# A change to a kernel

A Trainium2 kernel in Tile. Each change is traced through the code before it is run; then its result is given, and at the end why.

## The inputs

From the reference program:

~~~python
D_MODEL = 2048
BATCH = 1
SEQ = 256
DEPTH = 1
CHUNK = 64
D_MIX = D_MODEL
D_MLSTM = D_MIX // 2
MLSTM_HEADS = 4
MLSTM_HEAD_DIM = D_MLSTM // MLSTM_HEADS
D_RGLRU = D_MIX - D_MLSTM
RG_BLOCKS = 8
RG_BLOCK_DIM = D_RGLRU // RG_BLOCKS
CONV_WIDTH = 4
RG_C = 8.0
D_FF = 5632
FFN_WEIGHT = 0.5
ALPHA = float((2 * DEPTH) ** 0.25)
BETA = float((8 * DEPTH) ** -0.25)
LN_EPS = 1e-5
N_SUBLAYERS = 3
IN_COLS = 4 * D_MLSTM + 2 * MLSTM_HEADS + 2 * D_RGLRU
kernel_name = "hybrid_mlstm_rglru_macaron_block"
_drawn_inputs = setup_inputs
def setup_inputs(seed: int = 0) -> dict:
    key = jax.random.key(seed)
    ks = jax.random.split(key, 24)
    nrm = jax.random.normal
    f32 = jnp.float32
    x = nrm(ks[0], (BATCH, SEQ, D_MODEL), f32)
    c = nrm(ks[1], (BATCH, D_MODEL), f32)
    w_ada = nrm(ks[2], (DEPTH, D_MODEL, N_SUBLAYERS * 3 * D_MODEL), f32) * D_MODEL ** -0.5
    b_ada = 0.01 * nrm(ks[3], (DEPTH, N_SUBLAYERS * 3 * D_MODEL), f32)
    ffn1_w13 = nrm(ks[4], (DEPTH, D_MODEL, 2 * D_FF), f32) * D_MODEL ** -0.5
    ffn1_w2 = nrm(ks[5], (DEPTH, D_FF, D_MODEL), f32) * (D_FF ** -0.5 * BETA)
    w_in = nrm(ks[6], (DEPTH, D_MODEL, IN_COLS), f32) * D_MODEL ** -0.5
    f_start = 4 * D_MLSTM + MLSTM_HEADS
    b_in = 0.01 * nrm(ks[7], (DEPTH, IN_COLS), f32)
    b_in = b_in.at[:, f_start:f_start + MLSTM_HEADS].add(
        jnp.linspace(3.0, 6.0, MLSTM_HEADS, dtype=f32))
    mlstm_norm_g = 1.0 + 0.02 * nrm(ks[8], (DEPTH, MLSTM_HEADS, MLSTM_HEAD_DIM), f32)
    rg_conv_w = nrm(ks[9], (DEPTH, CONV_WIDTH, D_RGLRU), f32) * CONV_WIDTH ** -0.5
    rg_conv_b = 0.01 * nrm(ks[10], (DEPTH, D_RGLRU), f32)
    rg_wa = nrm(ks[11], (DEPTH, RG_BLOCKS, RG_BLOCK_DIM, RG_BLOCK_DIM), f32) * RG_BLOCK_DIM ** -0.5
    rg_ba = 0.01 * nrm(ks[12], (DEPTH, D_RGLRU), f32)
    rg_wx = nrm(ks[13], (DEPTH, RG_BLOCKS, RG_BLOCK_DIM, RG_BLOCK_DIM), f32) * RG_BLOCK_DIM ** -0.5
    rg_bx = 0.01 * nrm(ks[14], (DEPTH, D_RGLRU), f32)
    a_pow = jax.random.uniform(ks[15], (DEPTH, D_RGLRU), f32, 0.9, 0.999)
    p = a_pow ** (1.0 / RG_C)
    rg_lambda = jnp.log(p) - jnp.log1p(-p)
    w_out = nrm(ks[16], (DEPTH, D_MIX, D_MODEL), f32) * (D_MIX ** -0.5 * BETA)
    ffn2_w13 = nrm(ks[17], (DEPTH, D_MODEL, 2 * D_FF), f32) * D_MODEL ** -0.5
    ffn2_w2 = nrm(ks[18], (DEPTH, D_FF, D_MODEL), f32) * (D_FF ** -0.5 * BETA)
    ln_g = 1.0 + 0.02 * nrm(ks[19], (DEPTH, N_SUBLAYERS, D_MODEL), f32)
    ln_b = 0.01 * nrm(ks[20], (DEPTH, N_SUBLAYERS, D_MODEL), f32)
    return {"x": x, "c": c, "w_ada": w_ada, "b_ada": b_ada,
            "ffn1_w13": ffn1_w13, "ffn1_w2": ffn1_w2,
            "w_in": w_in, "b_in": b_in, "mlstm_norm_g": mlstm_norm_g,
            "rg_conv_w": rg_conv_w, "rg_conv_b": rg_conv_b,
            "rg_wa": rg_wa, "rg_ba": rg_ba, "rg_wx": rg_wx, "rg_bx": rg_bx,
            "rg_lambda": rg_lambda, "w_out": w_out,
            "ffn2_w13": ffn2_w13, "ffn2_w2": ffn2_w2,
            "ln_g": ln_g, "ln_b": ln_b}
def setup_inputs(seed=0):
    import zlib
    import numpy as np
    out = dict(_drawn_inputs(seed))
    spreads = {}
    factors = {'b_ada': 4.294,
     'mlstm_norm_g': 8.0,
     'rg_conv_b': 8.0,
     'rg_ba': 8.0,
     'rg_bx': 8.0,
     'ln_b': 2.912}
    for name, (base, spread) in spreads.items():
        noise = np.random.default_rng([zlib.crc32(name.encode()), seed]).standard_normal(out[name].shape)
        drawn = base * np.exp(spread * noise) if base else spread * noise
        out[name] = __import__('jax').numpy.asarray(drawn.astype(out[name].dtype))
    for name, factor in factors.items():
        out[name] = (out[name] * factor).astype(out[name].dtype)
    return out
~~~

## The kernel

This version passes the check below. Parts that the changes do not touch are left out, as marked.

~~~python
from contextlib import ExitStack, contextmanager
from itertools import chain
import numpy as np
import concourse.bass as bass
import concourse.tile as tile
from concourse import mybir
from concourse._compat import with_exitstack
from concourse.masks import make_identity
F32 = mybir.dt.float32
F32R = mybir.dt.float32r
AF = mybir.ActivationFunctionType
ALU = mybir.AluOpType
P = 128
D = 2048
S = 256
KT = D // P
NT = S // P
DFF = 5632
NFF = DFF // P
H = 4
DH = 256
CW = 4
RG_C = 8.0
ALPHA = float(2.0 ** 0.25)
EPS = 1e-5
GRP = 8
STAGES = (3, 4, 4, 5)
RAMP = 24
KEPT = 3
EARLY = ((0, 0), (0, 1), (1, 0), (1, 1))
# ... lines 31 to 38 stand in the diff
    cst = ctx.enter_context(tc.tile_pool(name="cst", bufs=1))
    big = ctx.enter_context(tc.tile_pool(name="big", bufs=1))
    wp = ctx.enter_context(tc.tile_pool(name="wp", bufs=1))
    psp = ctx.enter_context(tc.tile_pool(name="psp", bufs=8, space=bass.MemoryType.PSUM))
    sm = ctx.enter_context(tc.tile_pool(name="sm", bufs=4))
    ph = ctx.enter_context(tc.tile_pool(name="ph", bufs=1))
    def slot(name, dtype=F32):
        return ph.tile([P, SLOT], dtype, tag="slot", bufs=6, name=name)
    def spare():
        return [slot(w, F32R)[:, 0:2048] for w in ("sh", "sl")]
    def bank(name):
        return psp.tile([P, 512], F32, tag="ps", name=name)
    wide = [False]
    n_raw = [1]
    def raw_tile(name):
        n_raw[0] += wide[0]
        if wide[0] and n_raw[0] % 3 == 0:
            return slot(name)[:, 0:D]
# ... lines 57 to 65 stand in the diff
        raw, name, into = tile
        hi, lo = into() if into else [wp.tile([P, 2048], F32R, tag=w, bufs=3, name=w[0] + name) for w in ("hi", "lo")]
        step = 512 if fine[0] else 2048
        cols = [slice(c, c + step) for c in range(0, 2048, step)]
        for w in cols:
            act.copy(cut(hi, w), like(raw[:, w], hi))
        for w in cols:
            low.tensor_sub(cut(lo, w), like(raw[:, w], lo), cut(hi, w).bitcast(F32))
        return hi, lo
    def load_w(src, name, into=None):
        return split(load(src, name, into), nc.scalar, nc.vector)
    def cut(t, w):
        return t[:, w] if len(t.shape) == 2 else t[:, w.start // P:w.stop // P, :]
    def like(ap, t):
        return ap if len(t.shape) == 2 else ap.rearrange("p (a b) -> p a b", b=P)
    class Pinned:
        def __init__(self, engine):
            self.engine = engine
            self.last = None
        def __getattr__(self, op):
            def issue(*args, **kw):
                self.last = getattr(self.engine, op)(*args, **kw)
                tc.keep_in_program_order(self.last)
                return self.last
            return issue
    V, A, G, T, Q = (Pinned(e) for e in (nc.vector, nc.scalar, nc.gpsimd, nc.tensor, nc.sync))
# ... lines 92 to 94 left out
    def behind():
        with ExitStack() as stack:
            for e in (V, A, G):
                stack.enter_context(tc.issue_after(e.last.ins))
            yield
    ident = cst.tile([P, P], F32, name="ident")
    make_identity(nc, ident)
    mhalf = cst.tile([P, 1], F32, name="mhalf")
    nc.gpsimd.memset(mhalf, -0.5)
    def rows_of(ps, col):
        for k in range(4):
            T.matmul(ps[:, k * P:(k + 1) * P], col[:, k:k + 1].to_broadcast([P, P]), ident, start=True, stop=True)
# ... lines 107 to 113 stand in the diff
    c_rows = [bank(f"pc{n}") for n in range(4)]
# ... lines 115 to 128 stand in the diff
        raw = raw_tile(f"ada{i}") if raw is None else raw
        base = badac[:, s, j, kt:kt + 1]
        cs = [slice(n * D // parts, (n + 1) * D // parts) for n in range(parts)]
        for c in cs:
            queue().dma_start(raw[:, c], a["w_ada"][i][:, c])
        for n, c in enumerate(cs):
            to = adac[:, s, j, kt:kt + 1] if n == parts - 1 else sc[:, n:n + 1]
            vec.tensor_tensor_reduce(raw[:, c], raw[:, c], scb[:, c], 1.0, base, ALU.mult, ALU.add, to)
            base = to
    def ada_until(s, j, kt):
        while any(key == (s, j, kt) for _, key in todo):
            ada_tile(V if wide[0] else nc.vector)
    def tick():
        credit[0] += credit[1]
        while todo and credit[0] >= 1.0:
            credit[0] -= 1.0
            ada_tile(V if wide[0] else nc.vector)
    def gate_rows(s, weight):
        ps = bank(f"adag{s}")
        nc.tensor.transpose(ps[0:KT, 0:P], adac[:, s, 2, :], ident)
# ... lines 149 to 155 stand in the diff
        r = sm.tile([P, 1], F32, tag="rs", name="rs" + name)
        nc.gpsimd.tensor_tensor(r, v, mhalf, op=ALU.pow)
        return r
    def modulate(s, ns, k0, k, act=nc.scalar, vec=nc.vector, kept=None):
        for kt in range(k0, k0 + k, 2):
            w = min(2, k0 + k - kt)
            ps = bank(f"tu{s}_{kt}")
            for j in range(w):
                for t in range(NT):
                    nc.tensor.transpose(ps[:, j * S + t * P:j * S + (t + 1) * P],
                                        ns[t][:, (kt + j) * P:(kt + j + 1) * P], ident)
            u = sm.tile([P, 2, S], F32, tag="u", bufs=2, name=f"u{s}_{kt}")
            if kept is not None:
# ... lines 169 to 173 left out
            cast = act.copy(uh[:, kt:kt + w, :], u[:, 0:w, :])
            end = vec.tensor_sub(ul[:, kt:kt + w, :], u[:, 0:w, :], uh[:, kt:kt + w, :].bitcast(F32))
        return cast, end
    def ln_rows(s):
        gb = []
        for w in ("ln_g", "ln_b"):
            r = raw_tile(f"{w}{s}")
            nc.sync.dma_start(r, a[w][s:s + 1, :].to_broadcast([P, D]))
            gb.append(r)
        return gb
    def both(k):
        return u2[:, k].rearrange("p w b -> p (w b)")
    def stat_u(ps, hl):
        hi, lo = hl
        for k in range(KT):
# ... lines 189 to 203 stand in the diff
        tk = slice(t * P, (t + 1) * P)
        o = like(ps, hi)
        for j in range(4):
            w = slice(j * 512, (j + 1) * 512)
            T.matmul(o, uh[:, 4 * k + j, tk], cut(hi, w), start=first and j == 0, stop=False)
            T.matmul(o, uh[:, 4 * k + j, tk], cut(lo, w), start=False, stop=False)
        between()
        if both:
            mov_low(ps, hl, k, t, last)
    def mov_low(ps, hl, k, t, last=False):
        o = like(ps, hl[0])
# ... lines 215 to 223 stand in the diff
    def rows(k):
        return lambda: [u2[:, i:i + 4].rearrange("p a w b -> p (a w b)") for i in (k, k + 4)]
    def residual(s, t, n, y, sts, add=None):
        c = slice(n * 512, (n + 1) * 512)
        g = sm.tile([P, 512], F32, tag="gy", bufs=2, name=f"gy{s}{t}{n}")
        nc.vector.tensor_mul(g, y, gate[:, c])
        (add or (nc.gpsimd if sts else nc.vector)).tensor_add(x[:, t, c], x[:, t, c], g)
        if sts:
            nc.vector.bn_stats(sts[t][:, n, :], x[:, t, c])
    def scale_x():
        for t in range(NT):
            A.mul(x[:, t, :], x[:, t, :], ALPHA)
    def rstd_in_order(var, nm, sign=1.0):
        v = sm.tile([P, 1], F32, tag="ve", name="ve" + nm)
        G.tensor_scalar(v, var, sign, EPS, op0=ALU.mult, op1=ALU.add)
        r = sm.tile([P, 1], F32, tag="rs", name="rs" + nm)
        G.tensor_tensor(r, v, mhalf, op=ALU.pow)
        return r
    def boundary(s, ps, hls, order, mm, sts, following, gated=False):
        cs = [slice(c, c + 512) for c in range(0, D, 512)]
        ready = ()
        if following:
            tiles, nm, ready, in_slots, fill, has_time, turn_at = following
            fw = {k: load(tiles[k], f"{nm}{k}", spare if k in in_slots else None) for k in ready}
# ... lines 248 to 253 left out
        def products(t):
            for n in order[t]:
                if (t, n) not in ps:
                    ps[t, n] = bank(f"tl{s}{t}{n}")
                end = mm(ps[t, n], t, n)
            return end
        def take(t, n):
            gy = ps[t, n]
            if not gated:
                gy = sm.tile([P, 512], F32, tag="gy", bufs=2, name=f"gy{s}{t}{n}")
# ... lines 264 to 277 left out
                diag = sm.tile([P, 512], F32, tag="gy", bufs=2, name=f"dm{s}{t}")[:, 0:P]
# ... lines 279 to 291 left out
                    junk = sm.tile([P, 512], F32, tag="gy" if t else "u", bufs=2, name=f"junk{s}{t}{n}")
# ... lines 293 to 328 left out
        def u_high(t, u, k, on_vector=False):
            to = uh[:, 4 * k:4 * k + 4, t * P:(t + 1) * P]
# ... lines 331 to 334 left out
        def u_low(t, u, k):
            tk = slice(t * P, (t + 1) * P)
# ... lines 337 to 340 left out
            return [wp.tile([P, 2048], F32R, tag=w, bufs=3, name=w[0] + name) for w in ("hi", "lo")]
        def high(raw, hl, i0=0, i1=4):
# ... lines 343 to 356 left out
        mrb, sums, tots = {}, {}, {}
# ... lines 358 to 365 left out
        end = products(1)
# ... lines 367 to 383 left out
        hl = {**fw, **{k: place(f"{nm}{k}") for k in late}}
# ... lines 385 to 441 left out
        for i, (ps, raw, k, j, first, last) in enumerate(whole):
# ... lines 443 to 471 left out
        if two:
            high(raw_of[late[1]], hl[late[1]], 2, 4)
            low(raw_of[late[1]], hl[late[1]])
        u_low(1, us[3], 3)
        mov_u(ps1, hl[3], 3, 1, False, True)
# ... lines 477 to 482 left out
        fine[0] = False
        nxt.append(([ps0, ps1], nps, more_hl, raws))
    def met(passed, src, nm):
        _, ps, hl, raws = passed
        pss = [ps, bank(f"{nm}b1")]
        alone = [k for k in range(4) if k not in raws]
        for k in range(4):
            if k:
                hl = split((raws[k], f"{nm}b{k}", None), nc.scalar, nc.vector) if k in raws else load_w(src[k], f"{nm}b{k}")
            if k in alone:
                mov_t(pss[0], hl, uh, ul, k * 4, 0, not raws and k == 0, k == alone[-1])
            mov_t(pss[1], hl, uh, ul, k * 4, 1, k == 0, k == 3)
# ... lines 495 to 524 stand in the diff
                swiglu(b, t, pg[t], pv[t])
        def swiglu(b, t, g, v):
            sg = sm.tile([P, 512], F32, tag="u", bufs=2, name=f"sg{s}{b}{t}")
            nc.scalar.activation(sg, g, AF.Silu)
            nc.vector.tensor_mul(sg, sg, v)
            to_turn.append((b, t, sg))
        def turn_one(end):
            if not to_turn:
                return
            b, t, sg = to_turn.pop(0)
            hth, htl = hts[4 * b // GRP]
            i = 4 * b % GRP
            tk = slice(t * P, (t + 1) * P)
            ps = bank(f"th{b}{t}")
            with tc.issue_after(end.ins):
                for j in range(4):
                    nc.tensor.transpose(ps[:, j * P:(j + 1) * P], sg[:, j * P:(j + 1) * P], ident)
            ps = ps.rearrange("p (a b) -> p a b", a=4)
            nc.scalar.copy(hth[:, i:i + 4, tk], ps)
            nc.vector.tensor_sub(htl[:, i:i + 4, tk], ps, hth[:, i:i + 4, tk].bitcast(F32))
            if to_make:
                swiglu(*to_make.pop(0))
        room = [r[:, 512 * i:512 * (i + 1)] for r in (*yacc, gate, x[:, 0, :], x[:, 1, :]) for i in range(4)]
        part = {}
# ... lines 549 to 552 left out
        def ramp(ns):
# ... lines 554 to 556 left out
            ns, turned, spent, rest = ns()
            for st, k in enumerate(STAGES):
                credit[:] = 0.0, RAMP_RATE[st]
                first, last = st == 0, st == len(STAGES) - 1
# ... lines 561 to 564 left out
                hls = {} if first else {0: ahead}
# ... lines 566 to 576 left out
                def products(b, p, pss, j0, j1, pe=nc.tensor):
                    order = [(t, j) for t in range(NT) for j in range(j0, j1)]
                    for t, j in order if b or p else sorted(order, key=lambda tj: tj[1]):
                        tk = slice(t * P, (t + 1) * P)
                        i = (2 * b + p) * k + j
                        hi, lo = tile_of(i // 4)
                        w = slice(i % 4 * 512, (i % 4 + 1) * 512)
                        go = j == 0 and (first or b != KEPT)
                        end = j == k - 1 and (last or b != KEPT)
# ... lines 586 to 589 left out
                if first:
# ... lines 591 to 608 left out
                    def whole(b, p, j):
                        i = 2 * b + p
                        for t in range(NT):
                            end = T.matmul(held[b, p][t], us[j // 2][:, j % 2, t * P:(t + 1) * P],
# ... lines 613 to 623 left out
                    for kt, spot in ((1, free), (2, None)):
# ... lines 625 to 629 left out
                        for g in EARLY:
                            end = whole(*g, kt)
# ... lines 632 to 634 left out
                for b in range(RAMP // 4):
                    for p in range(2):
# ... lines 637 to 647 left out
                        if (b, p) in held:
                            pss = held[b, p]
                        else:
                            pss = banks(b, p)
                            with ExitStack() as stack:
                                for m in made if b < 2 else ():
                                    stack.enter_context(tc.issue_after(m.ins))
                                if st == 1 and (b, p) == (0, 0):
                                    for j in range(k):
                                        for t in range(NT):
                                            end = nc.tensor.matmul(
                                                pss[t], unsplit[j][:, t * P:(t + 1) * P],
                                                ahead[0][:, j * 512:(j + 1) * 512], start=j == 0, stop=j == k - 1)
                                else:
                                    end = products(b, p, pss, 0, k)
                                for i in range(k if first else 0, 0 if last else min(3 * k, ((2 * b + p + 3) * k + 3) // 4)):
                                    tile_of(i)
                        if b != KEPT:
                            for t in range(NT):
                                if first:
                                    A.copy(part[b, p][t], pss[t])
                                else:
                                    (nc.vector if last else V).tensor_add(part[b, p][t], part[b, p][t], pss[t])
                        if first and b < 2 and p:
                            tile_of(4 + b)
                        turn_one(end)
                    if last and b < 4:
                        g, v = (kept if b == KEPT else {p: part[b, p] for p in range(2)}).values()
                        for t in range(NT):
                            swiglu(b, t, g[t], v[t])
                n_w += 3 * k
# ... lines 679 to 685 stand in the diff
                    nc.scalar.dma_start(rgp, a["rgp"])
                to_make.extend((b, t, part[b, 0][t], part[b, 1][t]) for b in (4, 5) for t in range(NT))
# ... lines 688 to 700 stand in the diff
            nk = len(grp) // 4
            for n in range(4):
                c = slice(n * 512, (n + 1) * 512)
                pss = [bank(f"py{gi}_{n}_{t}") for t in range(NT)]
                for k in range(nk):
                    kg = grp[0] // 4 + k
                    end = mov_w(pss, load_w(w2[kg * 4 + n], f"w2{s}_{kg}_{n}"), hth, htl, k * 4,
                                k == 0, k == nk - 1)
                    if n or k:
                        turn_one(end)
                for t in range(NT):
                    if gi == 0:
                        evac.append(nc.scalar.copy(yacc[t][:, c], pss[t]))
                    else:
                        nc.vector.tensor_add(yacc[t][:, c], yacc[t][:, c], pss[t])
        ps_last = {}
        def g2_kept(gi):
            hth, htl = hts[gi]
            for t in range(NT):
                for n in range(4):
                    ps_last[t, n] = bank(f"tl{s}{t}{n}")
            for n in range(4):
                for k in range(2):
                    hl = load_w(w2[(2 * gi + k) * 4 + n], f"w2{s}_{2 * gi + k}_{n}")
                    for t in range(NT):
# ... lines 726 to 789 stand in the diff
        fine[0] = True
# ... lines 791 to 796 stand in the diff
        nc.vector.tensor_scalar_add(q, z, 2.0)
        nc.vector.reciprocal(q, q)
        nc.vector.tensor_mul(z, z, q)
        nc.vector.tensor_mul(q, z, z)
        nc.vector.tensor_scalar_mul(dst, q, 1.0 / 17)
        for k in (15, 13, 11, 9, 7, 5, 3):
            nc.vector.scalar_tensor_tensor(dst, dst, 1.0 / k, q, op0=ALU.add, op1=ALU.mult)
        nc.vector.scalar_tensor_tensor(dst, dst, 1.0, z, op0=ALU.add, op1=ALU.mult)
        nc.vector.tensor_scalar_mul(dst, dst, 2.0)
# ... lines 806 to 809 left out
    def softplus_lambda():
        lam = rgp[:, 7, :]
        log1p_exp_neg(sp8, lam, spt[:, 2, :], spt[:, 3, :])
        nc.vector.tensor_scalar(spt[:, 4, :], lam, -1.0, 0.0, op0=ALU.mult, op1=ALU.max)
# ... lines 814 to 816 left out
    def mixer(following):
# ... lines 818 to 824 left out
        def proj(i0, n, dst, after=None):
# ... lines 826 to 833 left out
            r = sm.tile([P, 512], F32, tag="gy", bufs=2, name=name)
            nc.scalar.dma_start(r, src[:, c].to_broadcast([P, 512]))
            return r
        for n in range(2):
            c = slice(n * 512, (n + 1) * 512)
            w = [a["w_vo"][8 + n * 4 + k] for k in range(4)]
            if n == 0:
                passed = nxt.pop()
                pss = passed[0]
                credit[:] = -2.0, MIX_RATE
                og = slot("og")[:, 0:2048].rearrange("p (t d) -> p t d", t=NT)
            else:
                pss = met(passed, w, "o1")
# ... lines 847 to 856 left out
        hl = wp.tile([P, 2048], F32R, tag="hi", bufs=3, name="hif").rearrange("p (a b) -> p a b", b=P)
# ... lines 858 to 861 left out
        ig, fg, lf, z4, q4 = [ggt[0:4, i * S:(i + 1) * S] for i in range(5)]
# ... lines 863 to 1011 left out
        sts = new_stats(s)
        pss = {}
# ... lines 1014 to 1046 left out
        fine[0] = True
        order = ((2, 3, 0, 1), (2, 0, 3, 1))
        hls = {k: load_w(a["w_out"][k * 4 + 3], f"wo3{k}", {1: rows(8), 3: spare}.get(k)) for k in order[0]}
        def last(ps, t, n):
            for i, k in enumerate(order[t]):
                ah, al = (uh, ul) if k < 2 else (rh, rl)
                mov_t(ps, hls[k], ah, al, k % 2 * 4, t, i == 0, i == 3)
        boundary(s, {}, hls, ((3,), (3,)), last, sts, following)
    def start():
# ... lines 1056 to 1068 left out
        for t in range(NT):
# ... lines 1070 to 1075 left out
            nb = sm.tile([P, 1], F32, tag="nb", name=f"nbx{t}")
            if t == 0:
                V.tensor_scalar_add(badac[:, :, 1, :], badac[:, :, 1, :], 1.0)
# ... lines 1079 to 1082 left out
            mom.append((r, nb))
            c = slice(0, STAGES[0] * P)
            A.activation(n0[t][:, c], x[:, t, c], AF.Identity, bias=nb, scale=r)
            for j in range(STAGES[0]):
                T.transpose(turned[j][:, t * P:(t + 1) * P], n0[t][:, j * P:(j + 1) * P], ident)
            if t == 0:
                silu_rows()
            idle(spent[1], (13, 10)[t])
        def rest():
            c = slice(STAGES[0] * P, D)
            for t in range(NT):
                r, nb = mom[t]
                A.activation(n0[t][:, c], x[:, t, c], AF.Identity, bias=nb, scale=r)
        return n0, turned, spent, rest
    nxt = []
# ... lines 1098 to 1104 stand in the diff
    out += [(2, j, kt) for kt in range(KT) for j in range(2)] + [(2, 2, kt) for kt in range(KT)]
    return out
def _cols(w):
    k, n = w.shape
    return np.ascontiguousarray(w.reshape(k // P, P, n // P, P).transpose(2, 1, 0, 3)).reshape(n // P, P, k)
def _rows(w):
    k, n = w.shape
    return np.ascontiguousarray(w.reshape(k // 512, 4, P, n // 512, 512).transpose(0, 3, 2, 1, 4)).reshape(
        k // 512, n // 512, P, 2048)
def _chan(v):
    return np.ascontiguousarray(v.reshape(-1, P).T)
def _layout(x, c, w_ada, b_ada, ffn1_w13, ffn1_w2, w_in, b_in, mlstm_norm_g, rg_conv_w, rg_conv_b, rg_wa, rg_ba,
# ... lines 1117 to 1120 left out
    w = w_ada[0].reshape(D, 3, 3, KT, P).transpose(1, 2, 3, 4, 0)
    o["w_ada"] = np.stack([w[t] for t in _ada_tiles()])
    o["b_ada"] = _chan(b_ada[0])
    for i, (w13, w2) in enumerate(((ffn1_w13, ffn1_w2), (ffn2_w13, ffn2_w2)), 1):
        o[f"w13_{i}"] = np.concatenate([
            _rows(np.ascontiguousarray(w13[0][:, c + v:c + v + 512])).reshape(-1, P, 2048)
# ... lines 1127 to 1129 left out
    k0, tiles = 0, []
# ... lines 1131 to 1171 left out
~~~

## The check

Each version is built for the chip and then run in the instruction-level simulator with its race detector on. The run must end, and the outputs must be finite and agree with the reference within bounds. A version can fail by a data race, a semaphore race, a deadlock, NaN or inf, wrong values, a read of memory that it has not written, or a refusal by the build. The simulator fills memory that was never written with NaN and refuses most reads of bytes that still belong to an earlier tile. Tile gives a tile its slot at its first write; tiles of one tag take their slots in the order in which the code first writes them, while other ready work may be reordered; a deadlock over slots is found when the kernel is built.

## Change 1, to the kernel above

~~~diff
--- before.py
+++ after.py
@@ -31,8 +31,18 @@
 RAMP_RATE = (1.0, 0.8, 1.0, 0.6)
 FFN1_RATE = 0.88
 MIX_RATE = 0.5
-FFN2_RATE = 0.3
+FFN2_RATE = (0.8, 0.3)
 SLOT = 2176
+DOUBLE = (4, 6, 8)
+BY_DMA = DOUBLE
+class Held:
+    def __init__(self, tile):
+        self.tile = tile
+    def __getitem__(self, key):
+        if isinstance(self.tile, list):
+            p, t, c = key
+            return self.tile[t][p, c]
+        return self.tile[key]
 @with_exitstack
 def block_kernel(ctx: ExitStack, tc: tile.TileContext, a: dict, out: bass.AP):
     nc = tc.nc
@@ -57,9 +67,9 @@
         return wp.tile([P, 2048], F32, tag="raw", bufs=4, name=name)
     credit = [0.0, 0.0]
     fine = [False]
-    def load(src, name, into=None):
+    def load(src, name, into=None, raw=None):
         tick()
-        raw = raw_tile("r" + name)
+        raw = raw or raw_tile("r" + name)
         queue().dma_start(raw, src)
         return raw, name, into
     def split(tile, act, low):
@@ -107,7 +117,9 @@
     def idle(ps, n):
         for _ in range(n):
             T.matmul(ps[:, 0:P], ident, ident, start=True, stop=True)
-    scb = big.tile([P, D], F32, name="scb")
+    def row_tile(name):
+        return big.tile([P, D], F32, tag="row", bufs=2, name=name)
+    scb = row_tile("scb")
     sc = cst.tile([P, KT], F32, name="sc")
     nc.scalar.dma_start(sc, a["c"])
     nc.scalar.activation(sc, sc, AF.Silu)
@@ -115,14 +127,18 @@
     idle(c_rows[3], 9)
     for n in range(4):
         rows_of(c_rows[n], sc[:, 4 * n:4 * n + 4])
-    x = big.tile([P, NT, D], F32, name="x")
+    def tokens(name):
+        return big.tile([P, NT, D], F32, tag="x", name=name)
+    x = Held(tokens("x0"))
     u2 = big.tile([P, KT, 2, S], F32R, name="u2")
     uh, ul = u2[:, :, 0, :], u2[:, :, 1, :]
     badac = cst.tile([P, 3, 3, KT], F32, name="badac")
     adac = cst.tile([P, 3, 3, KT], F32, name="adac")
     modc = adac[:, :, 0:2, :]
-    gate = big.tile([P, D], F32, name="gate")
-    rowd = ctx.enter_context(tc.tile_pool(name="dr", bufs=1, space=bass.MemoryType.DRAM)).tile([KT, P], F32, name="rowd")
+    gate = Held(row_tile("gate0"))
+    dr = ctx.enter_context(tc.tile_pool(name="dr", bufs=1, space=bass.MemoryType.DRAM))
+    rowd = dr.tile([KT, P], F32, name="rowd")
+    xd = dr.tile([P, NT, D], F32, name="xd")
     todo = list(enumerate(_ada_tiles()))
     def ada_tile(vec=nc.vector, parts=1, raw=None):
         i, (s, j, kt) = todo.pop(0)
@@ -149,7 +165,9 @@
         row = sm.tile([KT, P], F32, tag="grow", bufs=1, name=f"grow{s}")
         nc.scalar.mul(row, ps[0:KT, 0:P], weight)
         nc.gpsimd.dma_start(rowd, row)
-        nc.gpsimd.dma_start(gate, rowd.rearrange("a b -> (a b)").rearrange("(o n) -> o n", o=1).to_broadcast([P, D]))
+        if s == 2:
+            gate.tile = row_tile("gate2")
+        nc.gpsimd.dma_start(gate[:, :], rowd.rearrange("a b -> (a b)").rearrange("(o n) -> o n", o=1).to_broadcast([P, D]))
     def rstd_of(var, name):
         v = sm.tile([P, 1], F32, tag="ve", name="ve" + name)
         nc.gpsimd.tensor_scalar_add(v, var, EPS)
@@ -189,15 +207,15 @@
             nc.tensor.matmul(ps, hi[:, k * P:(k + 1) * P], both(k), start=k == 0, stop=False)
         for k in range(KT):
             nc.tensor.matmul(ps[:, 0:S], lo[:, k * P:(k + 1) * P], uh[:, k, :], start=False, stop=k == KT - 1)
-    def mov_t(ps, hl, acth, actl, k0, t, first, last):
+    def mov_t(ps, hl, acth, actl, k0, t, first, last, pe=nc.tensor, **kw):
         hi, lo = hl
         tk = slice(t * P, (t + 1) * P)
         for j in range(4):
             w = slice(j * 512, (j + 1) * 512)
             o = like(ps, hi)
-            nc.tensor.matmul(o, acth[:, k0 + j, tk], cut(hi, w), start=first and j == 0, stop=False)
-            nc.tensor.matmul(o, acth[:, k0 + j, tk], cut(lo, w), start=False, stop=False)
-            end = nc.tensor.matmul(o, actl[:, k0 + j, tk], cut(hi, w), start=False, stop=last and j == 3)
+            pe.matmul(o, acth[:, k0 + j, tk], cut(hi, w), start=first and j == 0, stop=False, **kw)
+            pe.matmul(o, acth[:, k0 + j, tk], cut(lo, w), start=False, stop=False, **kw)
+            end = pe.matmul(o, actl[:, k0 + j, tk], cut(hi, w), start=False, stop=last and j == 3, **kw)
         return end
     def mov_u(ps, hl, k, t, first, last, between=lambda: None, both=True):
         hi, lo = hl
@@ -215,9 +233,9 @@
         for j in range(4):
             w = slice(j * 512, (j + 1) * 512)
             T.matmul(o, ul[:, 4 * k + j, t * P:(t + 1) * P], cut(hl[0], w), start=False, stop=last and j == 3)
-    def mov_w(pss, hl, acth, actl, k0, first, last):
+    def mov_w(pss, hl, acth, actl, k0, first, last, pe=nc.tensor):
         for t in range(NT):
-            end = mov_t(pss[t], hl, acth, actl, k0, t, first, last)
+            end = mov_t(pss[t], hl, acth, actl, k0, t, first, last, pe)
         return end
     def half(t):
         return lambda: [u[:, :, t * P:(t + 1) * P] for u in (uh, ul)]
@@ -495,30 +513,27 @@
         return pss
     def new_stats(s):
         return [sm.tile([P, 4, 6], F32, tag="sts", bufs=2, name=f"sts{s}{t}") for t in range(NT)]
-    def ffn(s, w13, w2, start, following=None):
+    def ffn(s, w13, w2, start, following):
         yacc = [slot(f"yacc{t}")[:, 0:D] for t in range(NT)]
         groups = [list(range(g, min(g + GRP, NFF))) for g in range(0, NFF, GRP)]
         hts = {}
         to_turn = []
         to_make = []
         evac = []
-        b0 = RAMP // 4 if start else 0
+        b0 = RAMP // 4
         sts = new_stats(s)
         def new_h(gi):
             hts[gi] = [slot(f"{w}{gi}", F32R)[:, 0:GRP * S].rearrange("p (a b) -> p a b", a=GRP) for w in ("hth", "htl")]
-        def rows_block(b, passed=None):
+        def rows_block(b):
             i = 8 * (b - b0)
-            if passed:
-                pg, pv = passed[0], met(passed, w13[4:8], f"fv{s}")
-            else:
-                pg = [bank(f"fg{s}{b}{t}") for t in range(NT)]
-                for k in range(4):
-                    end = mov_w(pg, load_w(w13[i + k], f"fg{s}_{b}{k}"), uh, ul, k * 4, k == 0, k == 3)
-                    if k in (1, 2):
-                        turn_one(end)
-                pv = [bank(f"fv{s}{b}{t}") for t in range(NT)]
-                for k in range(4):
-                    mov_w(pv, load_w(w13[i + 4 + k], f"fv{s}_{b}{k}"), uh, ul, k * 4, k == 0, k == 3)
+            pg = [bank(f"fg{s}{b}{t}") for t in range(NT)]
+            for k in range(4):
+                end = mov_w(pg, load_w(w13[i + k], f"fg{s}_{b}{k}"), uh, ul, k * 4, k == 0, k == 3)
+                if k in (1, 2):
+                    turn_one(end)
+            pv = [bank(f"fv{s}{b}{t}") for t in range(NT)]
+            for k in range(4):
+                mov_w(pv, load_w(w13[i + 4 + k], f"fv{s}_{b}{k}"), uh, ul, k * 4, k == 0, k == 3)
             if 4 * b // GRP not in hts:
                 new_h(4 * b // GRP)
             for t in range(NT):
@@ -679,7 +694,7 @@
                 k0 += k
         def g1(gi):
             grp = groups[gi]
-            if start and gi == 2:
+            if gi == 2:
                 new_h(gi)
                 with tc.issue_after(evac[-1].ins):
                     nc.scalar.dma_start(bq, a["b_s"])
@@ -688,13 +703,12 @@
                 for t in range(NT):
                     swiglu(*to_make.pop(0))
                 return
-            if start and gi == 3:
+            if gi == 3:
                 for t in range(NT):
                     nc.scalar.dma_start(x[:, t, :], a["x"][t * P:(t + 1) * P, :])
                 scale_x()
             for b in range(grp[0] // 4, grp[-1] // 4 + 1):
-                if b or start:
-                    rows_block(b)
+                rows_block(b)
         def g2(gi):
             grp = groups[gi]
             hth, htl = hts[gi]
@@ -726,64 +740,23 @@
                         end = mov_t(ps_last[t, n], hl, hth, htl, k * 4, t, k == 0, False)
                     if n or k:
                         turn_one(end)
-        def closing(gi):
-            kgs = [(kg, hts[kg // 2], kg % 2 * 4) for kg in (2 * gi - 2, 2 * gi - 1, 2 * gi)]
-            pss, hls = {}, {}
-            def gated(k, into=None):
-                tile = load(w2[kgs[k][0] * 4 + 3], f"w2{s}l{k}", into)
-                for c in range(0, D, 512):
-                    nc.vector.tensor_mul(tile[0][:, c:c + 512], tile[0][:, c:c + 512], gate[:, 1536:])
-                hls[k] = split(tile, nc.scalar, nc.vector)
-            for i, (n, k) in enumerate(((0, 0), (0, 1), (1, 0), (0, 2), (1, 1), (1, 2), (2, 0), (2, 1), (2, 2))):
-                kg, h, k0 = kgs[k]
-                if not k:
-                    pss[n] = [bank(f"tl{s}{t}{n}") for t in range(NT)]
-                end = mov_w(pss[n], load_w(w2[kg * 4 + n], f"w2{s}_{kg}_{n}"), *h, k0, not k, k == 2)
-                if i:
-                    turn_one(end)
-                if i in (2, 5):
-                    gated(i // 2, half(i // 5))
-                if k == 2:
-                    for t in range(NT):
-                        residual(s, t, n, pss[n][t], sts, nc.vector)
-            credit[:] = 0.0, 0.0
-            fine[0] = True
-            gated(0)
-            def last(ps, t, n):
-                for i, (_, h, k0) in enumerate(kgs):
-                    end = mov_t(ps, hls[i], *h, k0, t, i == 0, i == 2)
-                return end
-            boundary(s, {}, hls, ((3,), (3,)), last, sts, None, True)
-        done = 0
-        if start is not None:
-            ramp(start)
-            credit[:] = 0.0, FFN1_RATE
-            done = 2
-            g2(0)
-        else:
-            credit[:] = -2.0, FFN2_RATE
-            rows_block(0, nxt.pop())
-        for gi in range(done, len(groups)):
+        ramp(start)
+        credit[:] = 0.0, FFN1_RATE
+        g2(0)
+        for gi in range(2, len(groups)):
             g1(gi)
-            if gi == 2 and not start:
-                scale_x()
             if gi == len(groups) - 2:
                 ada_until(s, 2, KT - 1)
                 gate_rows(s, 0.5)
                 credit[0] -= 2.0
-            if gi == len(groups) - 1 and following:
-                credit[:] = 0.0, 0.0
+            if gi == len(groups) - 1:
                 g2_kept(gi - 1)
-            elif gi == len(groups) - 1:
-                closing(gi)
-            elif gi:
+            else:
                 g2(gi - 1)
                 if gi == len(groups) - 2:
                     for t in range(NT):
                         for n in range(4):
                             residual(s, t, n, yacc[t][:, n * 512:(n + 1) * 512], None)
-        if not following:
-            return
         ada_until(s + 1, 1, KT - 1)
         hth, htl = hts[len(groups) - 1]
         credit[:] = 0.0, 0.0
@@ -791,6 +764,248 @@
         hls = [load_w(w2[(NFF // 4 - 1) * 4 + n], f"w2{s}l{n}", (spare, half(0), half(1), None)[n]) for n in range(4)]
         boundary(s, ps_last, hls, ((0, 1, 2, 3), (3, 0, 1, 2)),
                  lambda ps, t, n: mov_t(ps, hls[n], hth, htl, 0, t, False, True), sts, following)
+    def last_ffn(s, w13, w2):
+        n_b = NFF // 4
+        yacc = [slot(f"yacc{t}")[:, 0:D] for t in range(NT)]
+        sts = new_stats(s)
+        hts, to_turn = {}, []
+        def swiglu(b, t, g, v):
+            sg = sm.tile([P, 512], F32, tag="u", bufs=2, name=f"sg{s}{b}{t}")
+            nc.scalar.activation(sg, g, AF.Silu)
+            nc.vector.tensor_mul(sg, sg, v)
+            to_turn.append((b, t, sg))
+        def turn_one(end):
+            if not to_turn:
+                return
+            b, t, sg = to_turn.pop(0)
+            if b not in hts:
+                h = slot(f"ht{b}", F32R)[:, 0:2048].rearrange("p (w a b) -> p w a b", w=2, a=4)
+                hts[b] = h[:, 0], h[:, 1]
+            hth, htl = hts[b]
+            tk = slice(t * P, (t + 1) * P)
+            ps = bank(f"th{b}{t}")
+            with tc.issue_after(end.ins):
+                for j in range(4):
+                    nc.tensor.transpose(ps[:, j * P:(j + 1) * P], sg[:, j * P:(j + 1) * P], ident)
+            ps = ps.rearrange("p (a b) -> p a b", a=4)
+            nc.scalar.copy(hth[:, :, tk], ps)
+            nc.vector.tensor_sub(htl[:, :, tk], ps, hth[:, :, tk].bitcast(F32))
+        def rows_block(b, passed=None):
+            i = 8 * b
+            if passed:
+                pg, pv = passed[0], met(passed, w13[4:8], f"fv{s}")
+            else:
+                pg = [bank(f"fg{s}{b}{t}") for t in range(NT)]
+                for k in range(4):
+                    end = mov_w(pg, load_w(w13[i + k], f"fg{s}_{b}{k}"), uh, ul, k * 4, k == 0, k == 3)
+                    if k in (1, 2):
+                        turn_one(end)
+                pv = [bank(f"fv{s}{b}{t}") for t in range(NT)]
+                for k in range(4):
+                    mov_w(pv, load_w(w13[i + 4 + k], f"fv{s}_{b}{k}"), uh, ul, k * 4, k == 0, k == 3)
+            for t in range(NT):
+                swiglu(b, t, pg[t], pv[t])
+        def sums(q, to):
+            f = raw_tile(f"sums{q}").rearrange("p (a b) -> p a b", b=P)
+            for t in range(NT):
+                tk, k = slice(t * P, (t + 1) * P), slice(8 * q, 8 * q + 8)
+                nc.vector.tensor_add(f[:, 8 * t:8 * t + 8, :], uh[:, k, tk].bitcast(F32), ul[:, k, tk].bitcast(F32))
+            a11, a12, a21, a22 = (f[:, 4 * i:4 * i + 4, :] for i in range(4))
+            nc.vector.tensor_sub(a22, a21, a22)
+            nc.vector.tensor_sub(a21, a21, a11)
+            nc.vector.tensor_sub(a11, a22, a11)
+            nc.vector.tensor_add(a12, a12, a11)
+            hi, lo = to()
+            nc.scalar.copy(hi, f)
+            nc.vector.tensor_sub(lo, f, hi.bitcast(F32))
+            return hi, lo
+        def in_x():
+            both = big.tile([P, 2, KT, P], F32R, tag="x", name="ws0")
+            return both[:, 0], both[:, 1]
+        def in_slot():
+            return [t.rearrange("p (a b) -> p a b", b=P) for t in (
+                slot("ws1", F32R)[:, 0:2048], big.tile([P, D], F32R, tag="row", bufs=2, name="ws1l"))]
+        def yx_tile(kgs, n, k, pss, first, last):
+            hth, htl = hts[kgs[k]]
+            return mov_w(pss, load_w(w2[kgs[k] * 4 + n], f"w2{s}_{kgs[k]}_{n}"), hth, htl, 0, first, last, T)
+        def x_tiles(kgs, ns):
+            for n in ns:
+                pss = [bank(f"py{kgs[0]}_{n}_{t}") for t in range(NT)]
+                for k in range(2):
+                    yield yx_tile(kgs, n, k, pss, not k, k == 1)
+                c = slice(n * 512, (n + 1) * 512)
+                for t in range(NT):
+                    if kgs[0] == 0:
+                        nc.scalar.copy(yacc[t][:, c], pss[t])
+                    else:
+                        nc.vector.tensor_add(yacc[t][:, c], yacc[t][:, c], pss[t])
+        def fast_block(b, ws, xs, plan):
+            i = 8 * b
+            quads = len(ws)
+            dma = b in BY_DMA
+            W, vec = {}, nc.vector
+            f, ps = {}, {}
+            done = {}
+            def part(bk, hl, h, k0, t, first, last, again=False):
+                return mov_t(bk, hl, *h, k0, t, first, last, T, skip_group_check=again)
+            def fresh(q, k, row=False):
+                n = f"fw{s}_{b}{2 * q + k}"
+                return load(w13[i + 2 * q + k], n, None, row_tile(n) if row else None)
+            def halves(tile, w=""):
+                return split((tile[0], tile[1] + w, None), nc.scalar, nc.vector)
+            def seen(key, tag, bk, q):
+                if q == 0:
+                    f[key] = sm.tile([P, 512], F32, tag=tag, bufs=2, name=f"f{key}{s}{b}")
+                    nc.scalar.copy(f[key], bk)
+                else:
+                    vec.tensor_add(f[key], f[key], bk)
+            def at(key):
+                if key not in ps:
+                    ps[key] = bank(f"f{key}{b}")
+                return ps[key]
+            n_at, count = {}, {}
+            single = quads == 1
+            uses = {"2": quads + 2 * single, "4": quads + 2 * single, "5": quads, "3": quads}
+            def normal(key, hl, h, k0, t):
+                n_at[key] = n_at.get(key, 0) + 1
+                return part(at(key), hl, h, k0, t, n_at[key] == 1, n_at[key] == uses[key])
+            u = uh, ul
+            vs = []
+            for w in plan:
+                q = done.get(w, 0)
+                done[w] = q + 1
+                ku = 8 * q
+                if w == "P1":
+                    W["a", q] = fresh(q, 0, q == 0)
+                    if q:
+                        del ps["1"]
+                    end = part(at("1"), halves(W["a", q]), u, ku, 0, True, True)
+                    seen("1", "u", at("1"), q)
+                elif w == "P5":
+                    W["c", q] = fresh(q, 4, single and b >= 4)
+                    a, c = W["a", q], W["c", q]
+                    vec.tensor_sub(a[0], c[0], a[0])
+                    hl = halves(a, "p")
+                    if dma:
+                        nc.gpsimd.dma_start(c[0], w13[i + 2 * q + 5], accum_op=ALU.add)
+                    normal("5", hl, ws[q], 12, 0)
+                    if q == quads - 1:
+                        f["5"] = sm.tile([P, 512], F32, tag="gy", bufs=2, name=f"f5{s}{b}")
+                        nc.scalar.copy(f["5"], at("5"))
+                elif w == "P6":
+                    d = W["d", q] = fresh(q, 5, q == 1)
+                    vec.scalar_tensor_tensor(a[0], a[0], -1.0, d[0], op0=ALU.mult, op1=ALU.subtract)
+                    hl = halves(a, "q")
+                    if dma:
+                        nc.gpsimd.dma_start(a[0], w13[i + 2 * q + 1], accum_op=ALU.add)
+                    part(at("1"), hl, ws[q], 0, 0, False, True, True)
+                    seen("2", "gy", at("1"), q)
+                elif w == "P3":
+                    if single:
+                        part(at("5"), halves(d), ws[q], 4, 0, False, False, True)
+                    else:
+                        normal("3", halves(d), ws[q], 4, 0)
+                        if q:
+                            vec.tensor_add(f["2"], f["2"], f["5"])
+                            vec.tensor_add(f["2"], f["2"], at("3"))
+                elif w == "P7":
+                    c = W["c", q]
+                    if not dma:
+                        vec.tensor_add(c[0], c[0], d[0])
+                    part(at("1"), halves(c, "q"), ws[q], 8, 0, False, True, True)
+                    seen("3", "u", at("1"), q)
+                    if q:
+                        vec.tensor_add(f["5"], f["5"], f["3"])
+                elif w == "P2":
+                    W["b", q] = fresh(q, 1)
+                    normal("2", halves(W["b", q]), u, ku + 4, 0)
+                elif w == "P4":
+                    if not dma:
+                        vec.tensor_add(a[0], a[0], W["b", q][0])
+                    normal("4", halves(a, "r"), u, ku + 4, 1)
+                elif w == "G":
+                    hl = load_w(w13[i + 2 + q], f"fw{s}_{b}{2 + q}")
+                    for t in range(NT):
+                        normal("24"[t], hl, u, 8 + 4 * q, t)
+                elif w == "V":
+                    vs = [load_w(w13[i + 6 + k], f"fw{s}_{b}{6 + k}") for k in range(2)]
+                    for t in range(NT):
+                        for k in range(2):
+                            part(at("51"[t]), vs[k], u, 8 + 4 * k, t, False, k == 1, True)
+                    vec.tensor_add(f["2"], f["2"], at("5"))
+                    vec.tensor_add(f["5"], f["5"], at("1"))
+                elif w == "X":
+                    end = next(xs)
+                elif w == "t":
+                    turn_one(end)
+                for key, to in (("2", "1"), ("4", "3")):
+                    if n_at.get(key) == uses[key] and key not in count and to in f and done.get("P7", 0) == quads:
+                        count[key] = 1
+                        vec.tensor_add(f[to], f[to], at(key))
+                        nc.scalar.activation(f[to], f[to], AF.Silu)
+            for _ in xs:
+                assert False
+            for t, (h, v) in enumerate((("1", "2"), ("3", "5"))):
+                vec.tensor_mul(f[h], f[h], f[v])
+                to_turn.append((b, t, f[h]))
+        credit[:] = 0.0, FFN2_RATE[0]
+        rows_block(0, nxt.pop())
+        scale_x()
+        nc.gpsimd.dma_start(xd, x.tile)
+        rows_block(1)
+        credit[1] = FFN2_RATE[1]
+        ws = [sums(0, in_x)]
+        S4 = "P1 t X t P5 X P6 P3 X P7 P2 G P4 G X V".split()
+        S2 = "P1 t G t P5 X P6 P3 G P7 P2 X P4 V".split()
+        D6 = "P1 t X t P5 X P6 P3 X P7 P2 P4 P1 X P5 X P6 P3 X P7 P2 P4".split()
+        for b in range(2, n_b - 1, 2):
+            kgs = (b - 2, b - 1)
+            if b == 4:
+                ada_until(s, 2, KT - 1)
+                if DOUBLE:
+                    ws.append(sums(1, in_slot))
+            if b in DOUBLE:
+                fast_block(b, ws, x_tiles(kgs, (0, 1, 2)), D6)
+                fast_block(b + 1, ws[:1], x_tiles(kgs, (3,)), S2)
+            else:
+                fast_block(b, ws[:1], x_tiles(kgs, (0, 1)), S4)
+                fast_block(b + 1, ws[:1], x_tiles(kgs, (2, 3)), S4)
+        gate_rows(s, 0.5)
+        for t in range(NT):
+            for n in range(4):
+                c = slice(n * 512, (n + 1) * 512)
+                nc.vector.tensor_mul(yacc[t][:, c], yacc[t][:, c], gate[:, c])
+            nc.gpsimd.dma_start(yacc[t], xd[:, t, :], accum_op=ALU.add)
+        x.tile = yacc
+        pss, hls = {}, {}
+        kgs = tuple(range(n_b - 3, n_b))
+        def begun():
+            pss[0] = [bank(f"tl{s}{t}0") for t in range(NT)]
+            for k in range(2):
+                yield yx_tile(kgs, 0, k, pss[0], not k, False)
+        fast_block(n_b - 1, ws[:1], begun(), S2)
+        def gated(k, into=None):
+            tile = load(w2[kgs[k] * 4 + 3], f"w2{s}l{k}", into)
+            for c in range(0, D, 512):
+                nc.vector.tensor_mul(tile[0][:, c:c + 512], tile[0][:, c:c + 512], gate[:, 1536:])
+            hls[k] = split(tile, nc.scalar, nc.vector)
+        for i, (n, k) in enumerate(((1, 0), (1, 1), (0, 2), (1, 2), (2, 0), (2, 1), (2, 2))):
+            if not k:
+                pss[n] = [bank(f"tl{s}{t}{n}") for t in range(NT)]
+            end = mov_w(pss[n], load_w(w2[kgs[k] * 4 + n], f"w2{s}_{kgs[k]}_{n}"), *hts[kgs[k]], 0, not k, k == 2)
+            turn_one(end)
+            if i in (0, 3):
+                gated(1 + i // 3, half(i // 3))
+            if k == 2:
+                for t in range(NT):
+                    residual(s, t, n, pss[n][t], sts, nc.vector)
+        fine[0] = True
+        gated(0)
+        def last(ps, t, n):
+            for i in range(3):
+                end = mov_t(ps, hls[i], *hts[kgs[i]], 0, t, i == 0, i == 2)
+            return end
+        boundary(s, {}, hls, ((3,), (3,)), last, sts, None, True)
     def log1p_exp_neg(dst, src, z, q):
         nc.vector.scalar_tensor_tensor(z, src, -1.0, src, op0=ALU.mult, op1=ALU.max)
         nc.scalar.activation(z, z, AF.Exp, scale=-1.0)
@@ -1098,7 +1313,7 @@
     ffn(0, a["w13_1"], a["w2_1"], start, (a["w_vo"][8:16], "o", (0, 2, 1), (2,), (2, 3), False, 10))
     softplus_lambda()
     mixer((a["w13_2"][0:8], "f", (0, 1), (1,), (), True, 6))
-    ffn(2, a["w13_2"], a["w2_2"], None)
+    last_ffn(2, a["w13_2"], a["w2_2"])
 def _ada_tiles():
     out = [(0, j, kt) for kt in range(KT) for j in range(2)] + [(0, 2, kt) for kt in range(KT)]
     out += [(1, j, kt) for kt in range(KT) for j in range(2)] + [(1, 2, kt) for kt in range(KT)]
~~~

### Trace

1. The diff in order.
- Constants: `FFN2_RATE` becomes a pair. `DOUBLE = BY_DMA = (4, 6, 8)`. `Held` wraps a tile or a list of tiles.
- `load` takes an optional `raw`.
- `scb` and `gate` move to tag "row" of pool `big`, bufs=2. `x` moves to tag "x", bufs=1. A DRAM tile `xd` is added.
- `gate_rows` makes a new row tile when s == 2.
- `mov_t` and `mov_w` take `pe`, and `mov_t` also passes keywords on.
- `ffn` loses its no-start and no-following branches.
- `last_ffn` is new. `sums` fills `ws0` (tag "x") and `ws1` plus `ws1l` (tags "slot" and "row"). `fast_block` runs a seven-product scheme on PSUM banks "1" to "5", with raw tiles partly in "row". The end uses `xd` and `yacc` as the residual.
- The final call becomes `last_ffn`.

2. Is the seven-product algebra right? Write a11, a12 for token half 0 and a21, a22 for half 1. Write b11, b21 for the gate tiles and b12, b22 for the value tiles.
- `sums` leaves group 12 = a21−a22, group 8 = a21−a11, group 0 = a21−a22−a11, and group 4 = a12+a21−a22−a11.
- P5 uses b12−b11. P6 uses −(b12−b11)−b22. P7 uses b12+b22. P4 uses b11−b12−b22+b21.
- P1+P2 = a11b11+a12b21, the gate for t=0.
- P1+P6+P5+P3 reduces to a11b12+a12b22, the value for t=0.
- P1+P6+P7+P4 reduces to a21b11+a22b21, the gate for t=1.
- P1+P6+P7+P5 reduces to a21b12+a22b22, the value for t=1.
The final pairs `("1", "2"), ("3", "5")` match, so the values hold.

3. Do the plans drive the counters and generators to their ends?
- n_b = 44/4 = 11, so the loop takes b = 2, 4, 6, 8.
- S4 has four X, against two columns of two tiles. D6 has six X, against three columns. S2 has two X, against one column, or against `begun`.
- The closing `for _ in xs` runs the last evacuation and yields nothing, so the assert is silent.
- In a single block, `uses["2"]` = 3 is P2 plus two G, and `uses["4"]` = 3 is P4 plus two G. In a double block they are 2, from two P2 and two P4.
All of these agree.

4. Is every half of `hts` turned before it is read?
- Block 3's two `t` words turn block 2, and block 4's turn block 3. Block 4's first X reads hts[2]. Its second X reads hts[3] after both turns.
- In the tail, the calls after i = 0 and i = 1 turn both halves of block 10, and i = 2 reads hts[10].
No early read.

5. Do reopened banks accumulate properly? P6 and P7 add to bank "1" with `start` False after P1 set the bits there. The Trainium skill's PSUM page says a matmul without `first_mm` adds where the bit is set. No other group starts in that bank, because each X pair has its own banks. The reads by `seen` stand before the next writes in code, and Tile orders same-bank pairs. In a single block, P3 and V likewise add to bank "5" after `f["5"]` was copied from it. That is sound.

6. Are the accumulating DMAs legal? They are issued from `nc.gpsimd`. The Trainium skill's DMA page ties per-element accumulate to SWDGE, which is that queue. Their destinations `c[0]`, `a[0]` and `yacc[t]` are SBUF, with sources in DRAM. Tile orders them after the earlier reads. That is legal.

7. Does tag "slot" (bufs=6) hold? At block 5 the live tiles are yacc0, yacc1, ws1, ht2, ht3 and ht4, which makes six. ht5 is first written in block 6, after ht2 was last read in block 5. It just fits.

8. Does tag "x" (bufs=1) hold? `ws0` waits for x0. Its last readers are the scaling and `nc.gpsimd.dma_start(xd, x.tile)`, both earlier in code. Both tiles are 16 KiB per partition. Later reads go through `x.tile = yacc`. It closes.

9. Does tag "row" (bufs=2) hold? List its tiles in the order of their first writes, with lifetimes.
- scb: read by every `ada_tile`, the last issued by `tick()` in block 2.
- gate0: last read in the mixer's boundary.
- Block 2: `W["a", q] = fresh(q, 0, q == 0)` is a row tile. `fresh(q, 4, single and b >= 4)` is not a row tile, since b = 2. With scb that makes two, which fits.
- Block 3: `a` alone again, after block 2's `a` is last read.
- b == 4: `ws.append(sums(1, in_slot))` writes `ws1l`, made by `big.tile([P, D], F32R, tag="row", bufs=2, name="ws1l")`. It is the low half of ws[1].
- Block 4 (D6): `a` of q = 0, then `d` of q = 1 by `fresh(q, 5, q == 1)`. The first `a` is last read at P4 of q = 0, before `d` is loaded. With `ws1l` that makes two, which fits.
- Block 5 (S2): `a` by `q == 0`, and `c` by `single and b >= 4`. With `ws1l` that makes three.

10. Can `ws1l` be free by block 5? Block 5 gets `ws[:1]`, but blocks 6 and 8 get the whole `ws`. With q = 1 they read `ws[q]` in P5, P6, P3 and P7. Those matmuls go through `T`, pinned in program order after block 5's own. So `ws1l` keeps its slot until P7 of block 8.

11. Can block 5's `a` be free before `c` is written? P5 reads `vec.tensor_sub(a[0], c[0], a[0])`, which reads both tiles. Then `halves(a, "p")`, P6 and P4 read `a` again. The release of `a` therefore needs `c` to be loaded. The load of `c` needs a row slot: one is held by `a`, the other by `ws1l`. `ws1l` is released only after matmuls of block 8, which stand behind block 5's P5 on the pinned queue. P5's matmuls need the split of c − a. The cycle closes. No reordering helps, because tiles of the tag take slots in code order and both holders have uses that depend on `c`.

12. Could scb or gate0 supply a third slot? No. The tag has two slots in all, and both tiles are already counted as gone. `gate2` comes later, after block 9.

13. Is there an earlier refusal for space? The old scb and gate become two row slots of the same 8 KiB, and x keeps its size. `last_ffn` otherwise draws on existing tags, so no SBUF growth shows. Parts of the mixer and boundary are left out, but they do not change the count in step 9.

14. Weighing: the algebra, banks, counters and slot tag hold. The row tag needs three live tiles in block 5 with two slots, on every schedule. Slots are assigned while the kernel is built, so the deadlock should be met there, before any value is computed.

Verdict before the run: it deadlocks (chance of passing: 4 in 100).

### Result

The version deadlocked.

~~~text
DeadlockException: Deadlock detected!
Tile fw2_54_10334 (needed by I-10335, InstDMACopy from kernel.py::73) is waiting for a slot of tag 'row' of pool 'big' (bufs=2); all of that tag's slots are held by fw2_50_10266, ws1l_9782.
Tile rw22_3_3_10494 (needed by I-10495, InstDMACopy from kernel.py::73) is waiting for a slot of tag 'raw' of pool 'wp' (bufs=4); all of that tag's slots are held by rfw2_51_10474, rfw2_53_10425, rfw2_55_10388, rw22_2_3_10358.
If the tiles on a line above must be live at the same time, raise bufs= for their tag or give some of them another tag.
  line 1383, in kernel: with tile.TileContext(nc, schedule_with_timeline_sim=True) as tc:
~~~

## Trying a fix

Steps 9 to 11 found it: fw2_54 is block 5's `c`, fw2_50 its `a`, and ws1l holds the other 'row' slot. The 'raw' line follows. Blocks 7 and 10 (with gate2) repeat the count, so `c` must leave 'row' everywhere.

~~~diff
--- before.py
+++ after.py
@@ -883,5 +883,5 @@
                     seen("1", "u", at("1"), q)
                 elif w == "P5":
-                    W["c", q] = fresh(q, 4, single and b >= 4)
+                    W["c", q] = fresh(q, 4)
                     a, c = W["a", q], W["c", q]
                     vec.tensor_sub(a[0], c[0], a[0])
~~~

'row' now holds at most ws1l or gate2 beside one of `a` and `d`. In 'raw', a single block keeps `c` and `d` together from P6 to P7, beside short-lived tiles of G, X and the ada stream, within four slots; blocks 2 and 3 already put `c` there. The risk left is a later fault in the tail, the boundary or the values, which the early deadlock hid. Chance of passing: 77 in 100.

The patched version passed the check.

The pass confirms that the deadlock is gone; the patched version was not run on a chip. The patch cures the fault and gives up `c`'s place in "row". "`c` must leave 'row' everywhere" is too strong: block 9 comes after `ws1l`'s last read and before gate2, so `a` and `c` would fit there. The forecast's list for 'row' also omits scb, which stands beside `a` in block 2.

## Why change 1 failed

A slot is taken at a tile's first write and stays taken until its last access; where one instruction reads two tiles of a tag, both need slots at once, whatever the order of other work. That is Tile's slot rule, applied to `bufs=2`. Before the change `scb` and `gate` were each the only tile of their own default tag, and neither shared slots with weight tiles, so this wait could not arise.

On a chip. The build stops while the instructions are being ordered, so no program exists and nothing reaches a chip.

The trace in hindsight. Steps 9 to 11 decided it and hold. The trace did not foresee the message's second line, on 'raw', and it stopped counting at block 5, so it did not name the same shortage in blocks 7 and 10.

Step 9's last use of gate0, in the mixer's boundary, rests partly on left-out lines, as does step 13 on space. The message settles that neither scb nor gate0 held a slot. The patched version's pass supports, in the simulator, what steps 2 to 8 closed on algebra, plans, reopened banks, accumulating DMAs and tags "slot" and "x".

To carry over. When a change puts several tiles under one tag, list them in order of first write with their last reads, for each plan and block number, and count those live together against bufs. An overlap in code order alone may only be a wait; it is a deadlock where no holder's last access can come before the waiting tile's first write. Include a long-lived operand that skips a block but returns later, and an instruction that needs two tiles of the tag at once.
